# A change to a kernel

A Trainium2 kernel in raw Bass. Each change is traced through the code before it is run; then its result is given, and at the end why.

## The inputs

From the reference program:

~~~python
D_MODEL = 1024
BATCH = 1
SEQ = 256
DEPTH = 1
CHUNK = 64
D_MIX = 2 * D_MODEL
SSD_WIDTH = D_MIX // 2
SSD_HEAD_DIM = 64
SSD_HEADS = SSD_WIDTH // SSD_HEAD_DIM
SSD_GROUPS = 2
SSD_HPG = SSD_HEADS // SSD_GROUPS
SSD_STATE = 128
SSD_CONV = 4
SSD_CONV_CH = SSD_WIDTH + 2 * SSD_GROUPS * SSD_STATE
SC_WIDTH = D_MIX - SSD_WIDTH
SC_GROUP_DIM = 64
SC_GROUPS = SC_WIDTH // SC_GROUP_DIM
SC_CONV = 3
IN_COLS = SSD_WIDTH + SSD_CONV_CH + SSD_HEADS + 3 * SC_WIDTH
N_EXPERT_GROUPS = 4
EXPERTS_PER_GROUP = 8
N_EXPERTS = N_EXPERT_GROUPS * EXPERTS_PER_GROUP
TOP_K_IN_GROUP = 2
D_FF_EXPERT = D_MODEL // 2
EXPERT_BLOCK = 128
EPS = 1e-6
DEPTH_2 = 4
N_MIXERS = 3
N_FOX_LAYERS = (DEPTH_2 + 2) // 3
N_GLA_LAYERS = (DEPTH_2 + 1) // 3
N_GDN_LAYERS = DEPTH_2 // 3
RMS_EPS = 1e-6
FOX_HEADS = 8
FOX_HEAD_DIM = D_MODEL // FOX_HEADS
FOX_WIDTH = FOX_HEADS * FOX_HEAD_DIM
FOX_BLOCK = 128
FOX_FGATE_BIAS = 3.0
FOX_IN_DIM = 4 * FOX_WIDTH + FOX_HEADS
GLA_HEADS = 4
GLA_RANK = 16
def setup_inputs(seed=0):
    out = dict(first_inputs(seed))
    for name, value in second_inputs(seed + 1).items():
        if name != "x":
            out[name + "_2"] = value
    return out
def setup_inputs(seed=0):
    import zlib
    import numpy as np
    out = dict(_drawn_inputs(seed))
    spreads = {}
    factors = {'fox_q_gain_2': 8.0, 'fox_k_gain_2': 8.0, 'gla_o_gain_2': 4.555, 'gdn_o_gain_2': 5.685}
    for name, (base, spread) in spreads.items():
        noise = np.random.default_rng([zlib.crc32(name.encode()), seed]).standard_normal(out[name].shape)
        drawn = base * np.exp(spread * noise) if base else spread * noise
        out[name] = jnp.asarray(drawn.astype(out[name].dtype))
    for name, factor in factors.items():
        out[name] = (out[name] * factor).astype(out[name].dtype)
    return out
~~~

## The kernel

This version passes the check below. Parts that the changes do not touch are left out, as marked.

~~~python
from contextlib import ExitStack
import concourse.bass as bass
from concourse import mybir
F32 = mybir.dt.float32
F32R = mybir.dt.float32r
I32 = mybir.dt.int32
ALU = mybir.AluOpType
ACT = mybir.ActivationFunctionType
AX = mybir.AxisListType
P = 128
T = 256
NT = T // P
D = 1024
KD = D // P
BLK = 512
# ... lines 16 to 19 left out
UNITS = 4
UNIT = SLOT // UNITS
PARTS = 3
# ... lines 23 to 26 left out
GDN_QH, GDN_VH = 4, 8
# ... lines 28 to 43 left out
VCOL = {}
for _tab, _start in ((VEC_A, 0), (VEC_B, P)):
    for _name, _n in _tab:
        VCOL[_name] = _start
        _start += _n
LAYERS = ["ssd", "fox0", "gla", "gdn", "fox1"]
# ... lines 50 to 57 left out
PROJ_BASE, _n = {}, 0
for _l in LAYERS:
    PROJ_BASE[_l] = _n
    _n += 2 * COPIED_BLOCKS[_l]
OUT_GROUPS = {_l: 2 if _l == "ssd" else 1 for _l in LAYERS}
# ... lines 63 to 78 left out
ROWN = {}
_n = 0
for _name, _tiles in (("sc", 8), ("ssd", 8), ("fox0", 16), ("gla", 8), ("gdn_qk", 8), ("gdn_o", 8), ("fox1", 16)):
    ROWN[_name] = (len(ROWN), _n, _tiles)
# ... lines 83 to 93 left out
        _m += SHARE.get(_name, 1)
        SPREAD_END.append(_m)
        _n += 1
# ... lines 97 to 102 stand in the diff
X_BANKS = (6, 7, 4, 5)
X_GAIN = {"fox0": FIRST_GAIN, "gla": VCOL["norm_w"] + 8, "gdn": VCOL["norm_w"] + 16, "fox1": VCOL["norm_w"] + 24}
# ... lines 105 to 112 left out
def build(nc, x_in, norm_mix, w_in, ssd_conv_w, ssd_conv_b, dt_bias, a_log, d_skip, ssd_norm, sc_conv_w,
# ... lines 114 to 117 left out
    with ctx:
        def sb(name, shape, dt=F32):
            return ctx.enter_context(nc.sbuf_tensor(name, shape, dt))
# ... lines 121 to 124 left out
        hn = sb("hn", [P, NT, D])
# ... lines 126 to 131 left out
        spare = sb("spare", [P, 2 * KD * T + 2 * PARTS * UNIT])
        cm = sb("cm", [P, 44, T])
        vtm = sb("vtm", [P, NT, D])
# ... lines 135 to 137 left out
        ident = sb("ident", [P, P])
        ones = sb("ones", [P, P])
        qgain = sb("qgain", [P, 1])
        upper = sb("upper", [P, P])
        supper = sb("supper", [P, P])
        slower = sb("slower", [P, P])
# ... lines 144 to 147 left out
        vec = sb("vec", [P, 2 * P])
# ... lines 149 to 163 left out
        fall = sb("fall", [P, T])
        tok = sb("tok", [P, 8, 16])
        count_i = sb("count_i", [1, 1], I32)
        bank = [ctx.enter_context(nc.psum_tensor(f"bank{i}", [P, 512], F32)) for i in range(8)]
        cmf = cm[:].rearrange("p a b -> p (a b)")
        hnTf = hnT[:].rearrange("p a b -> p (a b)")
        def tiles(a, n, inner=T):
            return cmf[:, a * T:(a + n) * T].rearrange("p (n i) -> p n i", i=inner)
        def b2(i):
            return bank[i][:].rearrange("p (a b) -> p a b", b=T)
        def b4(i):
            return bank[i][:].rearrange("p (a b) -> p a b", b=P)
        s = {n: sem(n) for n in (
# ... lines 177 to 190 left out
            "fox_fall", "fox_bias", "fox_s", "fox_l", "fox_e", "fox_p", "fox_t", "fox_tc", "fox_o", "fox_oc",
            "fox_zs", "fox_zt", "fox_z",
# ... lines 193 to 206 stand in the diff
            return ident[0:R, r:r + 1].to_broadcast([R, n])
        def tf(a, n):
            return cmf[:, a * T:(a + n) * T]
# ... lines 210 to 234 left out
        f_n = tiles(33, 1, 2)[:, 0:2, :]
        f_s = tiles(33, 1, 2)[:, 2:4, :]
# ... lines 237 to 250 stand in the diff
        def released(n):
            for l in LAYERS:
# ... lines 253 to 268 left out
        def bank_units(layer, b):
            if KINDS[layer][b // 2] == "channels":
                return UNIT_BASE[layer] + 2 * b + 2
            return UNIT_BASE[layer] + UNITS * (b // 2 + 1)
# ... lines 273 to 386 left out
            def link(ins):
                n[0] += 1
                ins.then_inc(s["pool_chain"], 1)
                pool.wait_ge(s["pool_chain"], n[0])
# ... lines 391 to 415 left out
        def _(act):
            n_link = [0]
            def link(ins):
                n_link[0] += 1
                ins.then_inc(s["act_chain"], 1)
                act.wait_ge(s["act_chain"], n_link[0])
# ... lines 422 to 427 left out
            for tab, dst in zip((VEC_A, VEC_B), staged):
                at = 0
# ... lines 430 to 444 left out
            def high(end):
                for u in range(n_high[0], end):
                    n, w, width = unit_of(u)
                    act.wait_ge(ready[n % SLOTS], slot_value(n))
                    if u >= PARTS:
                        act.wait_ge(s["unit_done"], u - PARTS + 1)
                    af(part(w_h, u, width), w, ACT.Copy).then_inc(s["high_ready"], 1)
                n_high[0] = max(n_high[0], end)
# ... lines 453 to 466 left out
            def small_high(name, w, cols):
                act.wait_ge(s["small_done"], LATE.index(name) + 1)
                af(sw_h[:, :, 0:cols], w, ACT.Copy).then_inc(s["sw_high"], 1)
# ... lines 470 to 477 stand in the diff
                    small_high(name, w, cols)
                    high(n + 4)
                    for t in range(NT):
                        act.wait_ge(s["gained"], t + 1)
                        af(sqf[:, t * D:(t + 1) * D], vtm[:, t, :], ACT.Square, accum_out=ss[:, 8 + t:9 + t]).then_inc(s["ss_ready"], 1)
# ... lines 483 to 491 left out
            def out_high(name, pair, src, n=1):
# ... lines 493 to 495 left out
                af(hnT_h[:, k:k + 2 * n, :], src, ACT.Copy).then_inc(s["out_high"], n)
            def norm_copies(u, col, split=True):
                for b in (0, 2):
                    act.wait_ge(s["turned"], 4 * u + b + 1)
                    for j in (0, 1):
                        i = af(hnT[:, 2 * b + j, :], b2(4 if b and not split else 6)[:, j, :], ACT.Copy,
                               scale=vec[:, col + 2 * b + j:col + 2 * b + j + 1])
# ... lines 503 to 506 left out
            def copy_bank(layer, b, dst, scale=1.0):
                g = PROJ_BASE[layer] + b
                done = bank_units(layer, b)
# ... lines 510 to 520 left out
            def silu_z(z0, summed):
                act.wait_ge(s["sq_summed"], summed)
                for b in (0, 1):
                    af(sq[:, b].rearrange("p a b -> p (a b)"), cmf[:, (z0 + 4 * b) * T:(z0 + 4 * b + 4) * T],
                       ACT.Tanh).then_inc(s["z_tanh"], 1)
# ... lines 526 to 668 left out
            def gla():
# ... lines 670 to 675 left out
                for b in range(4):
                    copy_bank("gla", 4 + b, vtm[:, b % 2, (b // 2) * BLK:(b // 2 + 1) * BLK], ss[:, 4 + b % 2:5 + b % 2])
                    if b:
                        act.wait_ge(s["gla_step"], 3)
                        dst, src, scale = ((20, 16, 1.0), (24, 16, -1.0), (28, 28, 1.0))[b - 1]
                        af(tf(dst, 4), tf(src, 4), ACT.Exp, scale=scale / 16).then_inc(s["gla_exp"], 1)
# ... lines 682 to 696 left out
            def gdn():
                late_start("gdn", w_ab[:], 16)
                high(UNIT_BASE["gdn"] + UNITS + PARTS)
                softplus_row(SOFT_USE["gdn"], rows[:, 1, :], rows[:, 2, :], 8)
# ... lines 701 to 706 stand in the diff
                    if 1 <= k <= 2:
                        act.wait_ge(s["gdn_conv_done"], k)
# ... lines 709 to 736 stand in the diff
                    squares("gdn_o", k, tf(4 * k, 4))
                for b in range(4):
                    act.wait_ge(s["spread_used"], SPREAD_USED["gdn_o"] + b + 1)
                    out_high("gdn", b, tiles(16 + 2 * b, 2))
# ... lines 741 to 746 left out
        def _(dve):
            v = nc.vector
            n_link = [0]
            def link(ins):
                n_link[0] += 1
                ins.then_inc(s["dve_chain"], 1)
                dve.wait_ge(s["dve_chain"], n_link[0])
# ... lines 754 to 813 left out
            def low(end):
                for u in range(n_low[0], end):
                    _, w, width = unit_of(u)
                    dve.wait_ge(s["high_ready"], u + 1)
                    v.tensor_tensor(part(w_l, u, width), w, part(w_h, u, width).bitcast(F32),
                                    ALU.subtract).then_inc(s["low_ready"], 1)
                n_low[0] = max(n_low[0], end)
# ... lines 821 to 893 left out
            def add_projection(li):
                done = UNIT_BASE[LAYERS[li] + "_out"] + 2 * UNITS * (OUT_GROUPS[LAYERS[li]] - 1)
                following = FOLLOWING[LAYERS[li]]
                late = following in LATE
                for k in range(4):
# ... lines 899 to 905 left out
                    dve.wait_ge(s["unit_done"], done + UNITS * (n + 1))
                    dst = x_res[:, t, n * BLK:(n + 1) * BLK]
                    v.tensor_tensor(dst, bank[(t + 2 * n + OUT_BANK[LAYERS[li]]) % 4][:], dst, ALU.add).then_inc(s["x_ready"], 1)
                if late:
                    x_lows(following, (2, 3))
            def silu_z(name, z0):
                li = Z_USE[name]
                for b in (0, 1):
                    dve.wait_ge(s["z_tanh"], 2 * li + b + 1)
                    z = tf(z0 + 4 * b, 4)
# ... lines 916 to 925 stand in the diff
                            x = v.tensor_scalar(dst[i], src[i], w, None, ALU.mult)
                        elif d == 0:
                            x = v.tensor_scalar(dst[i], src[i], w, vec[:, bias + i:bias + i + 1], ALU.mult, ALU.add)
                        else:
                            x = v.scalar_tensor_tensor(out=dst[i][:, d:T], in0=src[i][:, 0:T - d], scalar=w,
                                                       in1=dst[i][:, d:T], op0=ALU.mult, op1=ALU.add)
                    if d < taps - 1:
# ... lines 933 to 941 stand in the diff
                v.scalar_tensor_tensor(out=tf(t0, 4), in0=vtm[:, 1, :], scalar=1.0, in1=vtm[:, 0, :],
                                       op0=ALU.add, op1=ALU.mult).then_inc(done[0], 1)
                dve.wait_ge(*done)
# ... lines 945 to 950 left out
            v.tensor_scalar(vec[:, P + 32:P + 96], vec[:, P + 32:P + 96], 0.5, None, ALU.mult).then_inc(s["vec_ready"], 1)
# ... lines 952 to 978 left out
            for k in range(3):
                copied("ssd", 2 * k + 2)
                turned = bank_units("ssd", SSD_TANH_AFTER[k]) + PARTS
# ... lines 982 to 1279 left out
            def gla():
# ... lines 1281 to 1326 left out
                for c in range(3):
                    state, before = gla_states[c % 2], gla_states[(c + 1) % 2]
# ... lines 1329 to 1351 left out
            def gdn():
# ... lines 1353 to 1366 left out
                def gdn_conv(k):
                    for b in (2 * k, 2 * k + 1):
# ... lines 1369 to 1380 stand in the diff
                for b in range(8, 12):
                    scaled_copy("gdn", b, tf(2 * b, 2), 0.5)
                low(UNIT_BASE["gdn_out"] + PARTS)
                dve.wait_ge(s["gdn_last"], 1)
                v.tensor_tensor(tok[:, 4, 0:8], bank[5][:, T + 32:T + 40], tok[:, 0, 0:8],
                                ALU.subtract).then_inc(s["gdn_col_step"], 1)
                def qk_out(i, spread):
                    return v.scalar_tensor_tensor(out=cm[:, i, :], in0=spread, scalar=float(P) ** -0.5 if i < 4 else 1.0,
# ... lines 1389 to 1465 stand in the diff
                dve.wait_ge(s["gdn_oc"], 4)
                link(v.tensor_tensor(tf(16, 8), tf(16, 8), tf(0, 8), ALU.mult))
# ... lines 1468 to 1478 left out
        def _(pe):
            mm, tr = nc.tensor.matmul, nc.tensor.transpose
            def norm(name):
                u = NORMS.index(name)
                for t in range(NT):
                    pe.wait_ge(s["xn_ready"], NT * u + t + 1)
                    for k in range(4):
                        x = tr(b2(6 + k // 2)[:, k % 2, t * P:(t + 1) * P], hn[:, t, k * P:(k + 1) * P], ident[:])
                        if t == NT - 1 and k % 2:
                            x.then_inc(s["turned"], 1)
# ... lines 1489 to 1842 left out
                def keys(batches):
                    spread(name, 16, lambda i: [8 + i], batches)
                def scores(h):
                    k = occ * FOX_H + h
                    if h >= 2:
                        pe.wait_ge(s["fox_l"], k - 1)
                    q, kk = cm[:, h, :], cm[:, 8 + h, :]
                    for t, (a, b) in enumerate(((0, P), (P, 3 * P))):
                        x = mm(bank[h % 2][:, a:b], q[:, t * P:(t + 1) * P], kk[:, 0:b - a], start=True, stop=True)
                    x.then_inc(s["fox_s"], 1)
# ... lines 1853 to 1860 left out
                def values(h):
                    k = occ * FOX_H + h
                    pe.wait_ge(s["fox_tc"], k + 1)
                    if h >= 2:
                        pe.wait_ge(s["fox_oc"], k - 1)
                    o, pt = bank[6 + h % 2], f_pt[h % 2]
                    mm(o[:, 0:P], vtm[:, 0, h * P:(h + 1) * P], pt[:, 0:P], start=True, stop=True)
                    mm(o[:, P:T], vtm[:, 0, h * P:(h + 1) * P], pt[:, P:2 * P], start=True, stop=False)
                    mm(o[:, P:T], vtm[:, 1, h * P:(h + 1) * P], pt[:, 2 * P:3 * P], start=False, stop=True)\
                        .then_inc(s["fox_o"], 1)
# ... lines 1871 to 1895 left out
            def gla():
# ... lines 1897 to 1918 left out
                def update(c):
                    t, lo = c // 2, 64 * (c % 2)
                    for h in range(GLA_H):
                        x = mm(b2(2 * (c % 2) + h // 2)[:, h % 2, :], kdec[t][lo:lo + 64, h * P:(h + 1) * P],
                               vtm[lo:lo + 64, t, h * GLA_DV:(h + 1) * GLA_DV], start=True, stop=True)
                    x.then_inc(s["gla_st"], 1)
# ... lines 1925 to 1946 left out
            def gdn():
# ... lines 1948 to 1954 left out
                mm(bank[5][:, T + 32:T + 40], row_of(P - 1, P), tok[:, 0, 0:8], start=True, stop=True).then_inc(s["gdn_last"], 1)
# ... lines 1956 to 1958 left out
                sum_squares("gdn_qk", 8, lambda i: column(i, 8), [0])
                project("gdn", 5, 6)
                sum_squares("gdn_qk", 8, lambda i: column(i, 8), [1])
# ... lines 1962 to 2047 stand in the diff
                    x = mm(dst, u[2 + h // 4][:, h % 4, :], qkk[2 + h // 4][:, h % 4, :], start=False, stop=True)
                x.then_inc(s["gdn_o"], 1)
# ... lines 2050 to 2077 left out
~~~

## The check

Each version is built for the chip and then run in the instruction-level simulator with its race detector on. The run must end, and the outputs must be finite and agree with the reference within bounds. A version can fail by a data race, a semaphore race, a deadlock, NaN or inf, wrong values, a read of memory that it has not written, or a refusal by the build. The simulator fills memory that was never written with NaN and refuses most reads of bytes that still belong to an earlier tile.

## Change 1, to the kernel above

~~~diff
--- before.py
+++ after.py
@@ -97,6 +97,22 @@
 SUM_BANK = 4
 SSD_TANH_AFTER = (4, 7, 10)
 GDN_TANH_AFTER = (4, 6, 8, 10)
+HALF = P // 2
+INVERSE_STEPS = ((0, 0), (0, 1), (1, 0), (0, 2), (1, 1), (0, 3), (1, 2), (0, 4), (1, 3), (0, 5), (1, 4), (0, 6), (1, 5),
+                 (0, 7), (1, 6), (0, 8), (1, 7), (1, 8))
+POWER_STEPS, JOIN, OFF, USE = 5, 6, 7, 8
+def counted(done_in):
+    n, at = 0, {}
+    for c, r in INVERSE_STEPS:
+        for what in done_in(r):
+            n += 1
+            at[c, r, what] = n
+    return at
+POWERED = counted(lambda r: ["power"] if r < POWER_STEPS else [])
+UPDATED = counted(lambda r: ["update"] if 1 <= r < USE else [])
+HELD = counted(lambda r: (["turned"] if r == 0 else []) + (["power"] if r < POWER_STEPS - 1 else []) + (["turned"] if r == JOIN else []))
+HELD_T = counted(lambda r: ["power"] if r < POWER_STEPS else [])
+ROOTED = counted(lambda r: ["root"] if r < USE else [])
 X_BEFORE = {"moe": 4, "fox0": 6, "gla": 10, "gdn": 14, "fox1": 18, "end": 22}
 NORMS = ["ssd", "moe"]
 LATE = ["fox0", "gla", "gdn", "fox1"]
@@ -193,14 +209,15 @@
             "gla_gate_step", "gla_step", "gla_exp", "gla_qk", "gla_at", "gla_atc", "gla_kt",
             "gla_ktc", "gla_st", "gla_stc", "gla_o", "gla_oc",
             "gdn_row_free", "gdn_beta_exp", "gdn_last", "gdn_col_step", "gdn_conv_done", "gdn_qk_ready",
-            "gdn_xt", "gdn_xtc", "gdn_kt", "gdn_ktc", "gdn_bc", "gdn_arg", "gdn_exp", "gdn_x", "gdn_turned", "gdn_q_ready",
-            "gdn_qt_ready", "gdn_power", "gdn_r", "gdn_r_ready", "gdn_uw", "gdn_u_ready", "gdn_w_ready", "gdn_s",
-            "gdn_s_ready", "gdn_ws", "gdn_new", "gdn_o", "gdn_oc",
+            "gdn_xt", "gdn_xtc", "gdn_kt", "gdn_ktc", "gdn_bc", "gdn_arg", "gdn_exp", "gdn_masked", "gdn_tap", "gdn_x", "gdn_turned", "gdn_q_ready",
+            "gdn_qt_ready", "gdn_power", "gdn_r", "gdn_r_ready", "gdn_uw", "gdn_u_ready", "gdn_w_ready", "gdn_state",
+            "gdn_state_ready", "gdn_o", "gdn_oc",
         )}
         ready = [sem(f"slot_ready{i}") for i in range(SLOTS)]
         extra_ready = [sem(f"extra_ready{i}") for i in range(EXTRA)]
         ov_ready, ov_used = sem("ov_ready"), sem("ov_used")
         earlier = sb("earlier", [P, 8, 8])
+        eye2 = sb("eye2", [P, HALF])
         def column(r, R):
             return onehot[:, 15 - r:15 - r + R]
         def row_of(r, R, n=P):
@@ -237,14 +254,21 @@
         f_r = tiles(33, 1, 2)[:, 4:6, :]
         gla_states = (tiles(16, 4, GLA_DV), tiles(28, 4, GLA_DV))
         sqf = sq[:].rearrange("p a b c -> p (a b c)")
-        g_Q, g_QT, g_R, g_dt = ([a[:, i * 512:(i + 1) * 512] for a in (hnTf, sqf)] for i in range(4))
-        g_d = g_R
-        g_km, g_qm = [tiles(42, 1, P), tiles(40, 1, P)], [tiles(43, 1, P), tiles(41, 1, P)]
-        g_banks = [(0, 1, 4, 6, 7), (5, 4, 5, 2, 3)]
+        def by_head(a, d):
+            return a.rearrange("p (h d) -> p h d", d=d)
+        g_E = [[tf(24 + 4 * c + 2 * i, 2) for i in (0, 1)] for c in (0, 1)]
+        g_A = [by_head(hnTf[:, c * 1024:(c + 1) * 1024], P) for c in (0, 1)]
+        g_pow = [a.rearrange("p (k h d) -> p k h d", k=4, d=HALF) for a in (spare[:, 0:2048], spare[:, 2048:4096])]
+        g_Q, g_R = [a[:, 0] for a in g_pow], [a[:, 3] for a in g_pow]
+        g_QT = [[a[:, 1 + i] for i in (0, 1)] for a in g_pow]
+        g_masked = [[tiles(40 + 2 * i, 2, P) for i in (0, 1)], [by_head(hn[:, 0, i * 512:(i + 1) * 512], P) for i in (0, 1)]]
+        g_quads = (slice(0, HALF), slice(HALF, P))
+        g_fall, g_kk = (0, 6), (1, 7)
+        g_banks = [(2, 3, 4), (5, 0, 1)]
         g_w = [hn[:, 0, i * 512:(i + 1) * 512] for i in (0, 1)]
         g_qd = [hn[:, 1, i * 512:(i + 1) * 512] for i in (0, 1)]
         g_u = [tf(8 + 2 * i, 2) for i in range(4)]
-        g_qkk = [tf(24 + 2 * i, 2) for i in range(4)]
+        g_qkk = [g_E[i // 2][i % 2] for i in range(4)]
         g_kbg, g_kdec = tf(32, 4), tf(36, 4)
         def slot_value(n):
             return 32 * (n // SLOTS + 1)
@@ -470,8 +494,8 @@
             def late_start(name, w, cols):
                 n = UNIT_BASE[name]
                 if name == "fox0":
+                    high(n + 3)
                     x_highs(name, range(4))
-                    high(n + 3)
                     act.wait_ge(s["moe_done"], 1)
                     for t in range(NT):
                         af(hn[:, t, :], x_res[:, t, :], ACT.Square, accum_out=ss[:, t:t + 1]).then_inc(s["ss_ready"], 1)
@@ -701,6 +725,14 @@
                 act.wait_ge(s["gdn_row_free"], 1)
                 af(rows[0:8, 0], rows[0:8, 2], ACT.Exp, scale=-1.0).then_inc(s["gdn_beta_exp"], 1)
                 for k, b in enumerate(GDN_TANH_AFTER):
+                    high(bank_units("gdn", 2 * k + 1) + PARTS + 1)
+                    act.wait_ge(s["proj_copied"], PROJ_BASE["gdn"] + 2 * k + 2)
+                    if k:
+                        act.wait_ge(s["gdn_conv_done"], k)
+                    for i in range(4):
+                        w = VCOL["gdn_conv_w"] + 4 * k + 16 * 3 + i
+                        x = af(vtm[:, 0, i * T:(i + 1) * T], cm[:, 4 * k + i, :], ACT.Copy, scale=vec[:, w:w + 1])
+                    x.then_inc(s["gdn_tap"], 1)
                     high(UNIT_BASE["gdn"] + UNITS * (b // 2) + 2 * (b % 2 + 1) + PARTS)
                     act.wait_ge(s["lin_ready"], 3 + k + 1)
                     af(vtm[:, 1, :], vtm[:, 0, :], ACT.Tanh).then_inc(s["tanh_ready"], 1)
@@ -709,28 +741,44 @@
                         squares("gdn_qk", k - 1, tf(4 * (k - 1), 4))
                 high(UNIT_BASE["gdn_out"] + PARTS)
                 own_copies("gdn", 12)
-                silu_z(16, ROWN["gdn_qk"][1] // 4 + 2)
                 act.wait_ge(s["gdn_col_step"], 1)
                 af(tok[:, 4:6, 0:8], tok[:, 4:6, 0:8], ACT.Exp).then_inc(s["gdn_col_step"], 1)
-                for c in range(NT):
-                    for hf in (0, 1):
-                        act.wait_ge(s["gdn_arg"], 2 * c + hf + 1)
-                        if c == 1:
-                            af(g_qd[hf], bank[g_banks[hf][0]][:], ACT.Exp)
-                        af(g_dt[hf], g_dt[hf], ACT.Exp)
-                        af(g_d[hf], g_d[hf], ACT.Exp, scale=-1.0).then_inc(s["gdn_exp"], 1)
-                    for hf in (0, 1):
-                        act.wait_ge(s["gdn_turned"], 2 * c + hf + 1)
-                        af(g_Q[hf], bank[g_banks[hf][3]][:], ACT.Copy).then_inc(s["gdn_q_ready"], 1)
-                    for j in range(5):
+                def decay(c, hf):
+                    act.wait_ge(s["gdn_bc"], 2 * c + hf + 1)
+                    for j in range(4):
+                        h = 4 * hf + j
+                        af(g_E[c][hf][:, j * P:(j + 1) * P], b4(g_fall[hf])[:, j, :], ACT.Abs,
+                           bias=tok[:, c, 8 + h:9 + h]).then_inc(s["gdn_arg"], 1)
+                    if c == 1:
+                        af(g_qd[hf], bank[g_fall[hf]][:], ACT.Exp)
+                    act.wait_ge(s["gdn_arg"], 8 * c + 4 * hf + 4)
+                    af(g_E[c][hf], g_E[c][hf], ACT.Exp, scale=-1.0).then_inc(s["gdn_exp"], 1)
+                decay(0, 0)
+                decay(0, 1)
+                for c, r in INVERSE_STEPS:
+                    b_q, b_qt, b_r = g_banks[c]
+                    if r == 0:
+                        act.wait_ge(s["gdn_turned"], c + 1)
+                        af(g_Q[c], by_head(bank[b_q][:], HALF), ACT.Copy).then_inc(s["gdn_q_ready"], 1)
+                    if (c, r) == (0, 0):
+                        decay(1, 0)
+                        decay(1, 1)
+                    if r < POWER_STEPS:
+                        act.wait_ge(s["gdn_power"], POWERED[c, r, "power"])
+                        af(g_QT[c][(r + 1) % 2], by_head(bank[b_qt][:], HALF), ACT.Copy).then_inc(s["gdn_qt_ready"], 1)
+                    if r < POWER_STEPS - 1:
+                        if r == 0:
+                            act.wait_ge(s["gdn_r_ready"], ROOTED[c, 0, "root"])
+                        af(g_Q[c], by_head(bank[b_q][:], HALF), ACT.Copy).then_inc(s["gdn_q_ready"], 1)
+                    if (c, r) == (1, 1):
+                        silu_z(16, ROWN["gdn_qk"][1] // 4 + 2)
+                    if r == JOIN:
+                        act.wait_ge(s["gdn_r"], UPDATED[c, r, "update"])
+                        af(g_Q[c][0:HALF], by_head(bank[b_q][:], HALF)[0:HALF], ACT.Copy).then_inc(s["gdn_q_ready"], 1)
+                    if r == USE:
                         for hf in (0, 1):
-                            act.wait_ge(s["gdn_power"], 12 * c + 2 * j + hf + 1)
-                            if j == 0:
-                                act.wait_ge(s["gdn_r_ready"], 14 * c + hf + 1)
-                            af(g_Q[hf], bank[g_banks[hf][3]][:], ACT.Copy).then_inc(s["gdn_q_ready"], 1)
-                    for hf in (0, 1):
-                        act.wait_ge(s["gdn_uw"], 2 * c + hf + 1)
-                        af(g_u[2 * c + hf], bank[g_banks[hf][3]][:], ACT.Copy).then_inc(s["gdn_u_ready"], 1)
+                            act.wait_ge(s["gdn_uw"], 2 * c + hf + 1)
+                            af(g_u[2 * c + hf], bank[6 + hf][:], ACT.Copy).then_inc(s["gdn_u_ready"], 1)
                 act.wait_ge(s["z_ready"], 2 * Z_USE["gdn"] + 2)
                 for k in range(2):
                     act.wait_ge(s["gdn_oc"], 2 * k + 2)
@@ -916,10 +964,14 @@
                     v.scalar_tensor_tensor(out=z, in0=sq[:, b].rearrange("p a b -> p (a b)"), scalar=1.0, in1=z,
                                            op0=ALU.add, op1=ALU.mult).then_inc(s["z_ready"], 1)
                 dve.wait_ge(s["z_ready"], 2 * li + 2)
-            def conv(src, dst, weights, stride, taps, bias=None, units=0):
+            def conv(src, dst, weights, stride, taps, bias=None, units=0, first=None):
                 n = len(src)
                 for d in range(taps):
                     tap = taps - 1 - d
+                    if d == 0 and first is not None:
+                        low(min(n_low[0] + 1, units))
+                        dve.wait_ge(*first)
+                        continue
                     for i in range(n):
                         w = vec[:, weights + stride * tap + i:weights + stride * tap + i + 1]
                         if d == 0 and bias is None:
@@ -933,9 +985,9 @@
                         link(x)
                         low(min(n_low[0] + 1, units))
                 return x
-            def conv_silu(k, t0, weights, stride, bias, done, units, turned):
+            def conv_silu(k, t0, weights, stride, bias, done, units, turned, first=None):
                 lin = [vtm[:, 0, i * T:(i + 1) * T] for i in range(4)]
-                conv([cm[:, t0 + i, :] for i in range(4)], lin, weights, stride, 4, bias, units).then_inc(s["lin_ready"], 1)
+                conv([cm[:, t0 + i, :] for i in range(4)], lin, weights, stride, 4, bias, units, first).then_inc(s["lin_ready"], 1)
                 low(turned)
                 dve.wait_ge(s["lin_ready"], k + 1)
                 dve.wait_ge(s["tanh_ready"], k + 1)
@@ -1369,12 +1421,15 @@
                         scaled_copy("gdn", b, tf(2 * b, 2))
                     dve.wait_ge(s["proj_copied"], PROJ_BASE["gdn"] + 2 * k + 2)
                     turned = bank_units("gdn", GDN_TANH_AFTER[k]) + PARTS
-                    conv_silu(3 + k, 4 * k, VCOL["gdn_conv_w"] + 4 * k, 16, None, (s["gdn_conv_done"], k + 1), turned, turned)
+                    conv_silu(3 + k, 4 * k, VCOL["gdn_conv_w"] + 4 * k, 16, None, (s["gdn_conv_done"], k + 1), turned, turned,
+                              (s["gdn_tap"], k + 1))
                 gdn_conv(0)
                 dve.wait_ge(s["row_turned"], ROW_TURN["gdn"])
                 v.tensor_copy(tok[:, 0:4, 0:8], bank[5][:, T:T + 32].rearrange("p (a b) -> p a b", a=4)).then_inc(s["col_ready"], 1)
                 dve.wait_ge(s["col_ready"], 2)
                 v.tensor_scalar(tok[:, 6:8, 0:8], tok[:, 2:4, 0:8], -1.0, None, ALU.mult)
+                v.tensor_scalar(tok[:, 0:2, 8:16], tok[:, 0:2, 0:8], -1.0, None, ALU.mult)
+                v.tensor_tensor(eye2[:], ident[:, 0:HALF], ident[:, HALF:P], ALU.add)
                 v.tensor_copy(tok[:, 5, 0:8], tok[:, 1, 0:8])
                 for k in (1, 2, 3):
                     gdn_conv(k)
@@ -1389,77 +1444,100 @@
                                                   in1=cm[:, i, :], op0=ALU.mult, op1=ALU.mult)
                 rownorm("gdn_qk", 8, 1.0, qk_out)
                 dve.sem_inc(s["gdn_qk_ready"], 1)
-                silu_z("gdn", 16)
-                for k in range(4):
-                    c, hf = k // 2, k % 2
-                    dve.wait_ge(s["gdn_xt"], k + 1)
-                    v.tensor_tensor(vtm[:, c, hf * BLK:(hf + 1) * BLK].rearrange("p (h d) -> p h d", h=4), b4(k % 2),
+                def values(c, hf):
+                    dve.wait_ge(s["gdn_xt"], 2 * c + hf + 1)
+                    v.tensor_tensor(by_head(vtm[:, c, hf * BLK:(hf + 1) * BLK], P), b4(6 + hf),
                                     tok[:, 2 + c, 4 * hf:4 * hf + 4].unsqueeze(2).to_broadcast([P, 4, P]),
                                     ALU.mult).then_inc(s["gdn_xtc"], 1)
-                dve.wait_ge(s["gdn_xtc"], 4)
-                dve.wait_ge(s["gdn_col_step"], 2)
-                link(v.tensor_tensor(tok[:, 5, 0:8], tok[:, 5, 0:8], tok[:, 3, 0:8], ALU.mult))
-                dve.wait_ge(s["gdn_kt"], 1)
-                for dst, b, col in ((g_kdec, 2, 4), (g_kbg, 3, 5)):
-                    x = v.tensor_tensor(dst.rearrange("p (h r d) -> p h r d", h=4, r=2), b4(b).unsqueeze(2).to_broadcast([P, 4, 2, P]),
-                                        tok[:, col, 0:8].rearrange("p (h r) -> p h r", r=2).unsqueeze(3).to_broadcast([P, 4, 2, P]),
-                                        ALU.mult)
-                x.then_inc(s["gdn_ktc"], 1)
-                dve.wait_ge(s["gdn_ktc"], 1)
-                for c in range(NT):
-                    for hf in (0, 1):
-                        b = g_banks[hf]
-                        dve.wait_ge(s["gdn_bc"], 2 * c + hf + 1)
-                        if c:
-                            dve.wait_ge(s["gdn_uw"], hf + 1)
-                        for j in range(4):
-                            col = tok[:, c, 4 * hf + j:4 * hf + j + 1]
-                            v.tensor_scalar(g_dt[hf][:, j * P:(j + 1) * P], b4(b[0])[:, j, :], col, 0.0, ALU.subtract, ALU.min)
-                            x = v.tensor_scalar(g_d[hf][:, j * P:(j + 1) * P], b4(b[0])[:, j, :], col, 0.0,
-                                                ALU.subtract, ALU.max)
-                        x.then_inc(s["gdn_arg"], 1)
-                        v.tensor_tensor(g_km[hf], b4(b[1])[:, 0:2, :], slower[:].unsqueeze(1).to_broadcast([P, 2, P]), ALU.mult)
-                        link(v.tensor_tensor(g_qm[hf], b4(b[1])[:, 2:4, :], upper[:].unsqueeze(1).to_broadcast([P, 2, P]), ALU.mult))
-                    for hf in (0, 1):
-                        dve.wait_ge(s["gdn_exp"], 2 * c + hf + 1)
-                        for j in range(4):
-                            h = 4 * hf + j
-                            x = v.scalar_tensor_tensor(out=g_QT[hf][:, j * P:(j + 1) * P], in0=g_km[hf][:, j // 2, :],
-                                                       scalar=tok[:, 6 + c, h:h + 1], in1=g_d[hf][:, j * P:(j + 1) * P],
-                                                       op0=ALU.mult, op1=ALU.mult)
-                        x.then_inc(s["gdn_x"], 1)
-                    def pairs(a):
-                        return a.rearrange("p (h r d) -> p h r d", h=2, r=2)
-                    for hf in (0, 1):
-                        dve.wait_ge(s["gdn_q_ready"], 12 * c + hf + 1)
-                        v.tensor_tensor(g_R[hf].rearrange("p (h d) -> p h d", h=4), g_Q[hf].rearrange("p (h d) -> p h d", h=4),
-                                        ident[:].unsqueeze(1).to_broadcast([P, 4, P]), ALU.add).then_inc(s["gdn_r_ready"], 1)
-                    for j in range(6):
+                def keys():
+                    dve.wait_ge(s["gdn_col_step"], 2)
+                    link(v.tensor_tensor(tok[:, 5, 0:8], tok[:, 5, 0:8], tok[:, 3, 0:8], ALU.mult))
+                    dve.wait_ge(s["gdn_kt"], 1)
+                    for dst, b, col in ((g_kdec, 6, 4), (g_kbg, 7, 5)):
+                        x = v.tensor_tensor(dst.rearrange("p (h r d) -> p h r d", h=4, r=2), b4(b).unsqueeze(2).to_broadcast([P, 4, 2, P]),
+                                            tok[:, col, 0:8].rearrange("p (h r) -> p h r", r=2).unsqueeze(3).to_broadcast([P, 4, 2, P]),
+                                            ALU.mult)
+                    x.then_inc(s["gdn_ktc"], 1)
+                def pairs(a):
+                    return a.rearrange("p (h r d) -> p h r d", h=2, r=2)
+                def masked(c, hf):
+                    dve.wait_ge(s["gdn_bc"], 2 * c + hf + 1)
+                    m, kk = g_masked[c][hf], b4(g_kk[hf])
+                    v.tensor_tensor(m[:, 0:2, :], kk[:, 0:2, :], slower[:].unsqueeze(1).to_broadcast([P, 2, P]), ALU.mult)
+                    v.tensor_tensor(m[:, 2:4, :], kk[:, 2:4, :], upper[:].unsqueeze(1).to_broadcast([P, 2, P]),
+                                    ALU.mult).then_inc(s["gdn_masked"], 1)
+                def delta(c, hf):
+                    dve.wait_ge(s["gdn_masked"], 2 * c + hf + 1)
+                    dve.wait_ge(s["gdn_exp"], 2 * c + hf + 1)
+                    for j in range(4):
+                        h = 4 * hf + j
+                        x = v.scalar_tensor_tensor(out=g_A[c][:, h, :], in0=g_masked[c][hf][:, j // 2, :], scalar=tok[:, 6 + c, h:h + 1],
+                                                   in1=g_E[c][hf][:, j * P:(j + 1) * P], op0=ALU.mult, op1=ALU.mult)
+                    x.then_inc(s["gdn_x"], 1)
+                def scores(c, hf):
+                    v.tensor_tensor(pairs(g_E[c][hf]), pairs(g_E[c][hf]),
+                                    g_masked[c][hf][:, 2:4, :].unsqueeze(2).to_broadcast([P, 2, 2, P]), ALU.mult)
+                def queries(hf):
+                    dve.wait_ge(s["gdn_exp"], 3 + hf)
+                    v.tensor_tensor(pairs(g_qd[hf]), pairs(g_qd[hf]),
+                                    cm[:, 2 * hf:2 * hf + 2, P:T].unsqueeze(2).to_broadcast([P, 2, 2, P]), ALU.mult)
+                for hf in (0, 1):
+                    masked(0, hf)
+                for hf in (0, 1):
+                    delta(0, hf)
+                for c, r in INVERSE_STEPS:
+                    b_q, b_qt, b_r = g_banks[c]
+                    rb, root = by_head(bank[b_r][:], HALF), g_A[c]
+                    if r == 0:
+                        dve.wait_ge(s["gdn_q_ready"], HELD[c, 0, "turned"])
+                        v.tensor_tensor(g_R[c], g_Q[c], eye2[:].unsqueeze(1).to_broadcast([P, 8, HALF]),
+                                        ALU.add).then_inc(s["gdn_r_ready"], 1)
+                    elif r < USE:
+                        dve.wait_ge(s["gdn_r"], UPDATED[c, r, "update"])
+                    if 1 <= r < POWER_STEPS:
+                        dve.wait_ge(s["gdn_r_ready"], ROOTED[c, r - 1, "root"])
+                        v.tensor_tensor(g_R[c], g_R[c], rb, ALU.add).then_inc(s["gdn_r_ready"], 1)
+                    elif r == POWER_STEPS:
+                        dve.wait_ge(s["gdn_r_ready"], ROOTED[c, r - 1, "root"])
+                        for q in g_quads:
+                            x = v.tensor_tensor(root[q, :, q], g_R[c][q], rb[q], ALU.add)
+                        x.then_inc(s["gdn_r_ready"], 1)
+                    elif r == JOIN:
+                        v.tensor_copy(g_QT[c][0][0:HALF], by_head(bank[b_qt][:], HALF)[0:HALF])
+                        v.memset(root[HALF:P, :, 0:HALF], 0.0).then_inc(s["gdn_r_ready"], 1)
+                    elif r == OFF:
+                        v.tensor_copy(root[0:HALF, :, HALF:P], rb[0:HALF]).then_inc(s["gdn_r_ready"], 1)
+                    if (c, r) == (0, 0):
                         for hf in (0, 1):
-                            dve.wait_ge(s["gdn_power"], 12 * c + 2 * j + hf + 1)
-                            v.tensor_copy(g_QT[hf], bank[g_banks[hf][4]][:]).then_inc(s["gdn_qt_ready"], 1)
+                            masked(1, hf)
                         for hf in (0, 1):
-                            dve.wait_ge(s["gdn_r"], 12 * c + 2 * j + hf + 1)
-                            dve.wait_ge(s["gdn_r_ready"], 14 * c + 2 * j + hf + 1)
-                            v.tensor_tensor(g_R[hf], g_R[hf], bank[g_banks[hf][2]][:], ALU.add).then_inc(s["gdn_r_ready"], 1)
-                        if j < 2:
-                            v.tensor_tensor(pairs(g_qkk[2 * c + j]), pairs(g_dt[j]), g_qm[j].unsqueeze(2).to_broadcast([P, 2, 2, P]),
-                                            ALU.mult)
-                            if c == 1:
-                                v.tensor_tensor(pairs(g_qd[j]), pairs(g_qd[j]),
-                                                cm[:, 2 * j:2 * j + 2, P:T].unsqueeze(2).to_broadcast([P, 2, 2, P]), ALU.mult)
-                    if c == 1:
+                            delta(1, hf)
+                    if c == 0 and r in (2, 3):
                         for hf in (0, 1):
-                            dve.wait_ge(s["gdn_uw"], 2 * c + hf + 1)
-                            v.tensor_copy(g_w[hf], bank[g_banks[hf][4]][:]).then_inc(s["gdn_w_ready"], 1)
-                dve.wait_ge(s["gdn_s"], 1)
+                            values(r - 2, hf)
+                    if c == 1 and r in (1, 2):
+                        scores(0, r - 1)
+                    if (c, r) == (0, 4):
+                        keys()
+                    if (c, r) == (1, 3):
+                        silu_z("gdn", 16)
+                    if (c, r) == (0, 5):
+                        for hf in (0, 1):
+                            queries(hf)
+                    if c == 1 and r in (4, 5):
+                        scores(1, r - 4)
+                    if (c, r) == (1, JOIN):
+                        dve.wait_ge(s["gdn_state"], 1)
+                        for k in (0, 1):
+                            x = v.tensor_copy(tf(40 + 2 * k, 2), bank[2 + k][:])
+                        x.then_inc(s["gdn_state_ready"], 1)
+                for hf in (0, 1):
+                    dve.wait_ge(s["gdn_uw"], 3 + hf)
+                    v.tensor_copy(g_w[hf], bank[2 + hf][:]).then_inc(s["gdn_w_ready"], 1)
+                dve.wait_ge(s["gdn_state"], 2)
                 for k in (0, 1):
-                    x = v.tensor_copy(tf(40 + 2 * k, 2), bank[k][:])
-                x.then_inc(s["gdn_s_ready"], 1)
-                dve.wait_ge(s["gdn_ws"], 1)
-                for k in (0, 1):
-                    x = v.tensor_tensor(g_u[2 + k], g_u[2 + k], bank[2 + k][:], ALU.subtract)
-                x.then_inc(s["gdn_new"], 1)
+                    x = v.tensor_tensor(g_u[2 + k], g_u[2 + k], bank[k][:], ALU.subtract)
+                x.then_inc(s["gdn_state_ready"], 1)
                 dve.wait_ge(s["gdn_o"], 1)
                 for k in range(4):
                     v.tensor_copy(tf(2 * k, 2), bank[4 + k][:]).then_inc(s["gdn_oc"], 1)
@@ -1962,86 +2040,128 @@
                 spread("gdn_qk", 8, lambda i: [i])
                 pe.wait_ge(s["gdn_conv_done"], 4)
                 pe.wait_ge(s["proj_copied"], PROJ_BASE["gdn"] + 12)
-                for k in range(4):
-                    c, hf = k // 2, k % 2
-                    if k >= 2:
-                        pe.wait_ge(s["gdn_xtc"], k - 1)
+                pe.wait_ge(s["gdn_qk_ready"], 1)
+                def turn_values(c, hf):
+                    if c:
+                        pe.wait_ge(s["gdn_xtc"], hf + 1)
                     for j in range(4):
-                        x = tr(b4(k % 2)[:, j, :], cm[:, 8 + 4 * hf + j, c * P:(c + 1) * P], ident[:])
+                        x = tr(b4(6 + hf)[:, j, :], cm[:, 8 + 4 * hf + j, c * P:(c + 1) * P], ident[:])
                     x.then_inc(s["gdn_xt"], 1)
-                pe.wait_ge(s["gdn_qk_ready"], 1)
-                for c in range(NT):
-                    for h in range(GDN_QH):
-                        x = tr(b4(2 + c)[:, h, :], cm[:, 4 + h, c * P:(c + 1) * P], ident[:])
-                x.then_inc(s["gdn_kt"], 1)
-                pe.wait_ge(s["gdn_xtc"], 4)
+                def turn_keys():
+                    pe.wait_ge(s["gdn_xtc"], 4)
+                    for c in range(NT):
+                        for h in range(GDN_QH):
+                            x = tr(b4(6 + c)[:, h, :], cm[:, 4 + h, c * P:(c + 1) * P], ident[:])
+                    x.then_inc(s["gdn_kt"], 1)
                 def blocks(a):
                     return a.rearrange("p (h d) -> p h d", d=P)
                 def decays(c, hf):
-                    b, cc = g_banks[hf], slice(c * P, (c + 1) * P)
+                    cc = slice(c * P, (c + 1) * P)
                     for j in range(4):
-                        mm(b4(b[0])[:, j, :], row_of(4 * hf + j, P), fall[:, cc], start=True, stop=True)
+                        mm(b4(g_fall[hf])[:, j, :], row_of(4 * hf + j, P), fall[:, cc], start=True, stop=True)
                     for j in range(2):
                         k = cm[:, 4 + 2 * hf + j, cc]
-                        mm(b4(b[1])[:, j, :], k, k, start=True, stop=True)
-                        x = mm(b4(b[1])[:, 2 + j, :], k, cm[:, 2 * hf + j, cc], start=True, stop=True)
+                        mm(b4(g_kk[hf])[:, j, :], k, k, start=True, stop=True)
+                        x = mm(b4(g_kk[hf])[:, 2 + j, :], k, cm[:, 2 * hf + j, cc], start=True, stop=True)
                     x.then_inc(s["gdn_bc"], 1)
-                decays(0, 0)
-                for c in range(NT):
-                    decays(c, 1)
-                    if c == 0:
-                        pe.wait_ge(s["gdn_ktc"], 1)
+                def halves(c):
+                    pe.wait_ge(s["gdn_x"], 2 * c + 2)
+                    held = by_head(bank[g_banks[c][0]][:], HALF)
+                    for h in range(8):
+                        for q in g_quads:
+                            x = mm(held[q, h, :], g_A[c][q, h, q], ident[q, q], start=True, stop=True)
+                    x.then_inc(s["gdn_turned"], 1)
+                def powers(c, r):
+                    Q, QT = by_head(bank[g_banks[c][0]][:], HALF), by_head(bank[g_banks[c][1]][:], HALF)
+                    pe.wait_ge(s["gdn_q_ready"], HELD[c, r - 1, "power"] if r else HELD[c, 0, "turned"])
+                    if r:
+                        pe.wait_ge(s["gdn_qt_ready"], HELD_T[c, r - 1, "power"])
+                    for h in range(8):
+                        for q in g_quads:
+                            lower = g_QT[c][r % 2][q, h, :] if r else g_A[c][q, h, q]
+                            if r < POWER_STEPS - 1:
+                                mm(Q[q, h, :], lower, g_Q[c][q, h, :], start=True, stop=True)
+                            x = mm(QT[q, h, :], g_Q[c][q, h, :], lower, start=True, stop=True)
+                    x.then_inc(s["gdn_power"], 1)
+                def update(c, r):
+                    R = by_head(bank[g_banks[c][2]][:], HALF)
+                    pe.wait_ge(s["gdn_qt_ready"], HELD_T[c, r - 1, "power"])
+                    pe.wait_ge(s["gdn_r_ready"], ROOTED[c, r - 1, "root"])
+                    for h in range(8):
+                        for q in g_quads:
+                            x = mm(R[q, h, :], g_QT[c][r % 2][q, h, :], g_R[c][q, h, :], start=True, stop=True)
+                    x.then_inc(s["gdn_r"], 1)
+                def join(c):
+                    first, second = by_head(bank[g_banks[c][0]][:], HALF), by_head(bank[g_banks[c][1]][:], HALF)
+                    upper_q, lower_q = g_quads
+                    pe.wait_ge(s["gdn_r_ready"], ROOTED[c, POWER_STEPS, "root"])
+                    for h in range(8):
+                        mm(first[upper_q, h, :], g_A[c][upper_q, h, upper_q], ident[upper_q, upper_q], start=True, stop=True)
+                    for h in range(8):
+                        x = mm(second[upper_q, h, :], g_A[c][lower_q, h, upper_q], g_A[c][lower_q, h, lower_q], start=True, stop=True)
+                    x.then_inc(s["gdn_r"], 1)
+                def corner(c):
+                    q, corner_bank = g_quads[0], by_head(bank[g_banks[c][2]][:], HALF)
+                    pe.wait_ge(s["gdn_q_ready"], HELD[c, JOIN, "turned"])
+                    pe.wait_ge(s["gdn_r_ready"], ROOTED[c, JOIN, "root"])
+                    for h in range(8):
+                        x = mm(corner_bank[q, h, :], g_Q[c][q, h, :], g_QT[c][0][q, h, :], start=True, stop=True)
+                    x.then_inc(s["gdn_r"], 1)
+                def use(c):
+                    pe.wait_ge(s["gdn_r_ready"], ROOTED[c, OFF, "root"])
+                    pe.wait_ge(s["gdn_ktc"], 1)
+                    if c:
+                        pe.wait_ge(s["gdn_state_ready"], 1)
                     for hf in (0, 1):
-                        pe.wait_ge(s["gdn_x"], 2 * c + hf + 1)
                         if c:
                             pe.wait_ge(s["gdn_u_ready"], hf + 1)
                         for j in range(4):
-                            x = tr(b4(g_banks[hf][3])[:, j, :], blocks(g_QT[hf])[:, j, :], ident[:])
-                        x.then_inc(s["gdn_turned"], 1)
-                    for j in range(6):
-                        for hf in (0, 1):
-                            Q, QT = blocks(g_Q[hf]), blocks(g_QT[hf])
-                            pe.wait_ge(s["gdn_q_ready"], 12 * c + 2 * j + hf + 1)
-                            if c or j:
-                                pe.wait_ge(s["gdn_qt_ready"], 12 * c + 2 * j + hf - 1)
-                            for h in range(4):
-                                if j < 5:
-                                    mm(b4(g_banks[hf][3])[:, h, :], QT[:, h, :], Q[:, h, :], start=True, stop=True)
-                                x = mm(b4(g_banks[hf][4])[:, h, :], Q[:, h, :], QT[:, h, :], start=True, stop=True)
-                            x.then_inc(s["gdn_power"], 1)
-                        for hf in (0, 1):
-                            QT, R = blocks(g_QT[hf]), blocks(g_R[hf])
-                            pe.wait_ge(s["gdn_qt_ready"], 12 * c + 2 * j + hf + 1)
-                            pe.wait_ge(s["gdn_r_ready"], 14 * c + 2 * j + hf + 1)
-                            for h in range(4):
-                                x = mm(b4(g_banks[hf][2])[:, h, :], QT[:, h, :], R[:, h, :], start=True, stop=True)
-                            x.then_inc(s["gdn_r"], 1)
-                    if c == 0:
-                        decays(1, 0)
-                    for hf in (0, 1):
-                        pe.wait_ge(s["gdn_r_ready"], 14 * c + 13 + hf)
-                        R = blocks(g_R[hf])
-                        for h in range(4):
-                            if c == 1:
-                                mm(b4(g_banks[hf][4])[:, h, :], blocks(g_kbg)[:, 4 * hf + h, :], R[:, h, :], start=True, stop=True)
-                            x = mm(b4(g_banks[hf][3])[:, h, :], R[:, h, :], vtm[:, c, (4 * hf + h) * P:(4 * hf + h + 1) * P],
-                                   start=True, stop=True)
+                            h = 4 * hf + j
+                            if c:
+                                mm(b4(2 + hf)[:, j, :], blocks(g_kbg)[:, h, :], g_A[c][:, h, :], start=True, stop=True)
+                            x = mm(b4(6 + hf)[:, j, :], g_A[c][:, h, :], vtm[:, c, h * P:(h + 1) * P], start=True, stop=True)
                         x.then_inc(s["gdn_uw"], 1)
-                pe.wait_ge(s["gdn_u_ready"], 4)
-                pe.wait_ge(s["gdn_w_ready"], 2)
                 u = [blocks(g_u[i]) for i in range(4)]
                 qkk = [blocks(g_qkk[i]) for i in range(4)]
                 state = tiles(40, 4, P)
+                def first_state():
+                    pe.wait_ge(s["gdn_u_ready"], 2)
+                    for h in range(8):
+                        x = mm(b4(2 + h // 4)[:, h % 4, :], blocks(g_kdec)[:, h, :], u[h // 4][:, h % 4, :], start=True, stop=True)
+                    x.then_inc(s["gdn_state"], 1)
+                decays(0, 0)
+                decays(0, 1)
+                halves(0)
+                for hf in (0, 1):
+                    decays(1, hf)
+                for c, r in INVERSE_STEPS:
+                    if (c, r) == (1, 0):
+                        halves(1)
+                    if r < POWER_STEPS:
+                        powers(c, r)
+                    if 1 <= r <= POWER_STEPS:
+                        update(c, r)
+                    if c == 1 and r in (0, 1):
+                        for hf in (0, 1):
+                            turn_values(r, hf)
+                    if (c, r) == (1, 2):
+                        turn_keys()
+                    if r == JOIN:
+                        join(c)
+                    if r == OFF:
+                        if c == 1:
+                            first_state()
+                        corner(c)
+                    if r == USE:
+                        use(c)
+                pe.wait_ge(s["gdn_u_ready"], 4)
+                pe.wait_ge(s["gdn_w_ready"], 2)
                 for h in range(8):
-                    x = mm(b4(h // 4)[:, h % 4, :], blocks(g_kdec)[:, h, :], u[h // 4][:, h % 4, :], start=True, stop=True)
-                x.then_inc(s["gdn_s"], 1)
+                    x = mm(b4(h // 4)[:, h % 4, :], blocks(g_w[h // 4])[:, h % 4, :], state[:, h, :], start=True, stop=True)
+                x.then_inc(s["gdn_state"], 1)
                 for h in range(8):
                     mm(b2(4 + h // 2)[:, h % 2, 0:P], u[h // 4][:, h % 4, :], qkk[h // 4][:, h % 4, :], start=True, stop=True)
-                pe.wait_ge(s["gdn_s_ready"], 1)
-                for h in range(8):
-                    x = mm(b4(2 + h // 4)[:, h % 4, :], blocks(g_w[h // 4])[:, h % 4, :], state[:, h, :], start=True, stop=True)
-                x.then_inc(s["gdn_ws"], 1)
-                pe.wait_ge(s["gdn_new"], 1)
+                pe.wait_ge(s["gdn_state_ready"], 2)
                 for h in range(8):
                     dst = b2(4 + h // 2)[:, h % 2, P:T]
                     mm(dst, state[:, h, :], blocks(g_qd[h // 4])[:, h % 4, :], start=True, stop=False)
~~~

### Trace

1. Hunks in order.
- Tables: `INVERSE_STEPS` (18 entries) and the counters POWERED, UPDATED, HELD, HELD_T, ROOTED.
- Semaphores: four out (gdn_s, gdn_s_ready, gdn_ws, gdn_new), four in (gdn_masked, gdn_tap, gdn_state, gdn_state_ready). New SBUF `eye2` [128, 64], 256 bytes.
- Views: g_E on cm 24..31, g_A on hnTf, g_pow on spare[0:4096], g_masked on cm 40..43 and hn[:,0]. Banks: fall (0,6), kk (1,7), c=0 (2,3,4), c=1 (5,0,1).
- ACT: fox0 `high` moved, first conv tap, `decay`, step loop, silu_z moved.
- DVE: `first=` in conv, negated tok[:, 0:2, 8:16], eye2, step loop.
- PE: halves, powers, update, join, corner, use, first_state.

2. Does `high(n + 3)` before `x_highs` block? Its last unit n+2 waits `unit_done` >= n+2-3+1 = n, that is, all earlier units. Those precede the fox0 projection and do not need its x highs. Whether another user holds the w_h bytes lies in omitted lines.

3. Conv tap. The weight column is 4k+48+i; `conv` at d=0 uses tap 3 with stride 16, the same column. ACT writes vtm[:,0] after proj_copied 2k+2 and, for k>0, gdn_conv_done k, whose increment sits on the op that last reads vtm. DVE waits gdn_tap k+1 before d=1 reads it.
   Can the added `high(bank_units(2k+1)+4)` deadlock? Its last unit waits for unit index bu to be done, the first beyond bank 2k+1. For k=0, bu=base+4, DVE must already have done 4 lows for banks 0 and 1, and `low(min(n_low[0] + 1, units))` stands before `wait_ge(*first)`, after which at least five are out. For k=1, the previous `low(turned)` reached bank_units(4)+3, beyond bank_units(3)+1; k=2 and 3 have similar margin. The existing tanh `high` in the same iteration demands later banks still, so PE's place in sum_squares is not newly strained.

4. Decay. E = exp(-|fall_j - col_i|) replaces both clamped forms. Under `slower` the difference has one sign and under `upper` the other, and each clamp equals the absolute value there up to sign. The bias tok[:, c, 8+h] is written once by DVE, followed by linked convs, long before gdn_qk_ready and gdn_bc. The four Abs results are awaited by gdn_arg 8c+4hf+4, at most 16, before the in-place Exp.

5. Reuse of banks 0,1,6,7 by decays(1). PE runs halves(0) first, which waits gdn_x 2. That needs gdn_exp 2 (Abs reads done) and gdn_masked 2 (kk reads done). halves(1) waits gdn_x 4, so banks 0 and 1 are free for c=1, and turn_values may take 6 and 7. For c=1 the g_qd Exp reads the fall bank before gdn_exp increments.

6. Counters against increments. gdn_r: update r=1..5, join r=6, corner r=7, seven per c, matching 1<=r<8. gdn_r_ready: r=0, 1..4, 5, 6, 7, eight per c. gdn_q_ready: turned, power r=0..3, JOIN, in the emission order of ACT. gdn_qt_ready and gdn_power: five each. All engines walk the same step list, so cumulative values agree.

7. Powers, r=0. halves gives Q = A^T; Q' = A^T A^T and QT' = A A. R = I + A^T through eye2, whose rows 64..127 carry ones at column p-64. Updates r=1..5 multiply by powers 2,4,8,16,32, enough for 64x64. ACT writes QT[(r+1)%2]; its earlier readers, powers(r-1) and update(r-1), precede powers(r) on PE, and the Trainium skill states that matmuls complete in program order. The second ACT write of Q at r=0 waits ROOTED[c,0], so R has read the first. For r>=1 no other reader remains after gdn_power.

8. Join. Root diagonals hold T1^T and T2^T. first = T1; second = A21^T T2^T; corner = T1^T A21^T T2^T, the upper-right block of the transposed inverse. DVE zeroes A21 only after gdn_r for JOIN. Upper right was zero by the mask and is overwritten at OFF. g_QT[c][0] was last read by update 4.

9. PE tiling. Could different row tiles hit one bank x quadrant? In halves, powers and update, upper rows write partitions 0..63 and lower rows 64..127. In join, `second` runs row tile 64 into partitions 0..63, but of bank b_qt, while `first` uses b_q. The earlier row-0 writes to b_qt are from powers(4), already waited on through HELD_T[4] in update(5). Starts at 0 and 64 are legal tile positions. Every matmul there has start=True and nothing accumulates, so cleared bits harm nothing.

10. Wait cycles. Step order ends (0,7),(1,6),(0,8),(1,7),(1,8). DVE at (1,6) first increments gdn_r_ready, then waits gdn_state 1. PE reaches first_state at (1,7) after use(0), needing ROOTED[0,7] (already given), ktc and u_ready 2. ACT supplies u_ready 2 at (0,8), waiting only on gdn_uw; ktc came from DVE's keys at (0,4). No cycle. values(0) at DVE (0,2) needs PE (1,0), earlier in the list; values(1) at (0,3) needs PE (1,1); keys at (0,4) needs PE (1,2), whose xtc 4 came from (0,3). silu_z: ACT (1,1), DVE (1,3).

11. Late banks. first_state writes 2 and 3 after JOIN of c=0 was read, ordered by corner(0) and use(0). use(1) writes 2+hf after gdn_state_ready 1 and 6+hf after u_ready hf+1. The w-state product uses banks 0 and 1 after w_ready 2, and DVE has read both by then. The o products use 4..7: bank 4 was read at OFF, 5 at JOIN, 6 and 7 by u_ready 4. The accumulation pair for each head is adjacent, so no foreign start=True intervenes.

12. SBUF aliases. State goes to cm 40..43 at (1,6); g_masked[0] is last read by scores(0,1) at (1,2). g_w overwrites hn[:,0] after scores(1,1) at (1,5), behind the gdn_uw wait. sq is free for silu_z since the scratch moved away. vtm is refilled after gdn_conv_done 4. u[0..1] overwrites cm 8..11 at (0,8), after both turn_values. spare[0:4096] is taken after gdn projections, since PE waited proj_copied; out_high comes at the end. The layout of spare is in omitted lines.

13. Weighing. No deciding fault shows in the printed lines. The riskiest new access is the join result in b_qt's upper half from row tile 64, closed by `pe.wait_ge(s["gdn_r_ready"], ROOTED[c, POWER_STEPS, "root"])` and HELD_T before it. Remaining doubt is the hidden layout of spare, for g_pow and for the earlier fox0 `high`. The forecast is a pass.

Verdict before the run: it passes the check (chance of passing: 77 in 100).

### Result

The version passed the check. It also gave the right result on a Trainium2 chip.

## Why change 1 passed

A near version deadlocked:

~~~text
DeadlockException: Deadlock detected!
simulate(): machine quiescent with 45 timeline(s) still parked — deadlock:
  core 0 I-11133: parked on SemWait { wait: SyncWait { sync_type: semaphore, id: 96, ant_name: Some("barrier_Pool_Activation_PE_DVE_SP_gather"), wait_mode: sem_ge_imm, wait_value: Some(4), wait_reg: None }, receive_overhead_ns: 8 }
  core 0 I-1507: parked on SemWait { wait: SyncWait { sync_type: semaphore, id: 137, ant_name: Some("unit_done"), wait_mode: sem_ge_imm, wait_value: Some(141), wait_reg: None }, receive_overhead_ns: 8 }
[cut]
~~~

From that version to this one:

~~~diff
--- before.py
+++ after.py
@@ -726,5 +726,5 @@
                 af(rows[0:8, 0], rows[0:8, 2], ACT.Exp, scale=-1.0).then_inc(s["gdn_beta_exp"], 1)
                 for k, b in enumerate(GDN_TANH_AFTER):
-                    high(UNIT_BASE["gdn"] + UNITS * (b // 2) + 2 * (b % 2 + 1) + PARTS)
+                    high(bank_units("gdn", 2 * k + 1) + PARTS + 1)
                     act.wait_ge(s["proj_copied"], PROJ_BASE["gdn"] + 2 * k + 2)
                     if k:
@@ -734,4 +734,5 @@
                         x = af(vtm[:, 0, i * T:(i + 1) * T], cm[:, 4 * k + i, :], ACT.Copy, scale=vec[:, w:w + 1])
                     x.then_inc(s["gdn_tap"], 1)
+                    high(UNIT_BASE["gdn"] + UNITS * (b // 2) + 2 * (b % 2 + 1) + PARTS)
                     act.wait_ge(s["lin_ready"], 3 + k + 1)
                     af(vtm[:, 1, :], vtm[:, 0, :], ACT.Tanh).then_inc(s["tanh_ready"], 1)
~~~

The new tap makes DVE wait for ACT inside the convolution: `dve.wait_ge(*first)` on `gdn_tap`. ACT's `high(end)` waits for `unit_done` at end - PARTS, and those units need DVE's own lows. Whatever ACT converts before the tap must therefore need only lows that DVE issues before that wait.

Here the pre-tap call `high(bank_units("gdn", 2 * k + 1) + PARTS + 1)` needs base+5 for k=0, with base being `UNIT_BASE["gdn"]`. Banks 0 and 1 need 4 units, and `low(min(n_low[0] + 1, units))` stands before the wait, after which at least five are out. For k=1 it needs base+9, and the previous `low(turned)` reached base+13.

The near version put the tanh-distance `high` before the tap. For k=0 (b=4) its end is base+13, so it needs `unit_done` at base+10. DVE has one low left before it parks, so ACT, PE and DVE wait in a ring. The later trips would just fit: k=1 needs base+14, and DVE has base+13 plus one. The hang is therefore likely at k=0. The message shows I-1507 parked on `unit_done` at 141. It names neither the engine nor the other side, and DVE's starting `n_low` is left out. The rule comes from the code. In the passing version the long `high` follows `then_inc(s["gdn_tap"], 1)`, when DVE can go on to `low(turned)`.

The trace in hindsight. The forecast was right. Step 3 decided it: it asked whether the early `high` could block and closed it with the low before `wait_ge(*first)`. Step 3 did not say that the tanh-distance `high` is safe only because it stands after the tap, which is what the near run shows. Step 13 ranked the join in `b_qt` as riskiest instead. Step 3's count for the passing version does not need DVE's unseen starting `n_low`: DVE has waited for banks 0 and 1 in `proj_copied` before the convolution, so at least 4 lows are out. Only the count for the near version's hang depends on it. Steps 2, 12 and 13 leave the `w_h` bytes and the layout of `spare` to left-out lines; the simulator pass settles those for the checker, and the chip gave the right result.

To carry over. When part of a computation moves to another engine and adds a wait between the two, count for the first trip what the producer must wait for before its increment, and check that the waiting engine has already issued all of it.
